# A change to a kernel

A Trainium2 kernel in raw Bass. Each change is traced through the code before it is run; then its result is given, and at the end why.

## The inputs

From the reference program:

~~~python
D_MODEL = 1024
BATCH = 1
SEQ = 256
DEPTH = 2
MIX_WIDTH = D_MODEL
ATTN_HEADS = 8
HEAD_DIM = 64
ATTN_WIDTH = ATTN_HEADS * HEAD_DIM
DILATED_PATTERNS = ((128, 1), (512, 4), (2048, 16))
QUERY_BLOCK = 128
ROPE_THETA = 500000.0
ROPE_DIM = HEAD_DIM // 4
POOL_WINDOWS = (2, 4, 8, 16)
POOL_GROUPS = len(POOL_WINDOWS)
POOL_WIDTH = MIX_WIDTH - ATTN_WIDTH
POOL_GROUP_DIM = POOL_WIDTH // POOL_GROUPS
AB_IN_WIDTH = 3 * ATTN_WIDTH + POOL_WIDTH
SGU_CHUNK = 128
SGU_GROUPS = 8
SGU_WIDTH = MIX_WIDTH
SGU_GROUP_DIM = SGU_WIDTH // SGU_GROUPS
PEER_HEADS = 8
PEER_N_KEYS = 128
PEER_EXPERTS = PEER_N_KEYS * PEER_N_KEYS
PEER_TOPK = 16
PEER_QUERY_DIM = 256
PEER_HALF_DIM = PEER_QUERY_DIM // 2
PEER_TOKEN_BLOCK = 512
N_EVEN = (DEPTH + 1) // 2
N_ODD = DEPTH // 2
RMS_EPS = 1e-6
NEG_INF = -1e30
kernel_name = "hybrid_dilated_pool_sgu_peer_encoder"
_drawn_inputs = setup_inputs
def setup_inputs(seed: int = 0) -> dict:
    key = jax.random.key(seed)
    ks = jax.random.split(key, 20)
    f32 = jnp.float32
    def nrm(k, shape, scale):
        return jax.random.normal(k, shape, f32) * scale
    return {
        "x": nrm(ks[0], (BATCH, SEQ, D_MODEL), 1.0),
        "norm_mix": 1.0 + nrm(ks[1], (DEPTH, D_MODEL), 0.02),
        "norm_ffn": 1.0 + nrm(ks[2], (DEPTH, D_MODEL), 0.02),
        "norm_final": 1.0 + nrm(ks[3], (D_MODEL,), 0.02),
        "ab_w_in": nrm(ks[4], (N_EVEN, D_MODEL, AB_IN_WIDTH), D_MODEL ** -0.5),
        "ab_w_out": nrm(ks[5], (N_EVEN, MIX_WIDTH, D_MODEL), MIX_WIDTH ** -0.5),
        "pool_w": nrm(ks[6], (N_EVEN, POOL_GROUPS, POOL_GROUP_DIM, POOL_GROUP_DIM), POOL_GROUP_DIM ** -0.5),
        "pool_scale": 1.0 + nrm(ks[7], (N_EVEN, POOL_WIDTH), 0.02),
        "c_w_in": nrm(ks[8], (N_ODD, D_MODEL, 2 * SGU_WIDTH), D_MODEL ** -0.5),
        "c_norm": 1.0 + nrm(ks[9], (N_ODD, SGU_WIDTH), 0.02),
        "c_w_s": nrm(ks[10], (N_ODD, SGU_GROUPS, SGU_CHUNK, SGU_CHUNK), SGU_CHUNK ** -0.5),
        "c_b_s": 1.0 + nrm(ks[11], (N_ODD, SGU_GROUPS, SGU_CHUNK), 0.02),
        "c_w_out": nrm(ks[12], (N_ODD, SGU_WIDTH, D_MODEL), SGU_WIDTH ** -0.5),
        "peer_w_q": nrm(ks[13], (DEPTH, D_MODEL, PEER_HEADS * PEER_QUERY_DIM), D_MODEL ** -0.5),
        "peer_sub_keys": nrm(ks[14], (DEPTH, PEER_HEADS, 2, PEER_N_KEYS, PEER_HALF_DIM), PEER_HALF_DIM ** -0.5),
        "peer_w_down": nrm(ks[15], (DEPTH, PEER_EXPERTS, D_MODEL), D_MODEL ** -0.5),
        "peer_w_up": nrm(ks[16], (DEPTH, PEER_EXPERTS, D_MODEL), PEER_HEADS ** -0.5),
    }
def setup_inputs(seed=0):
    import zlib
    import numpy as np
    out = dict(_drawn_inputs(seed))
    spreads = {}
    factors = {}
    for name, (base, spread) in spreads.items():
        noise = np.random.default_rng([zlib.crc32(name.encode()), seed]).standard_normal(out[name].shape)
        drawn = base * np.exp(spread * noise) if base else spread * noise
        out[name] = __import__('jax').numpy.asarray(drawn.astype(out[name].dtype))
    for name, factor in factors.items():
        out[name] = (out[name] * factor).astype(out[name].dtype)
    return out
~~~

## The kernel

This version passes the check below. Parts that the changes do not touch are left out, as marked.

~~~python
from contextlib import ExitStack
import numpy as np
import concourse.bass as bass
from concourse import mybir
F32 = mybir.dt.float32
F32R = mybir.dt.float32r
I32 = mybir.dt.int32
U32 = mybir.dt.uint32
ALU = mybir.AluOpType
ACT = mybir.ActivationFunctionType
AX = mybir.AxisListType
P = 128
LAYERS = 2
SEQ = 256
TILES = SEQ // P
DM = 1024
DC = DM // P
# ... lines 18 to 20 left out
HALF = DM // 2
# ... lines 22 to 27 left out
GROUPS = 8
RH = 8
HALVES = 2 * RH
KEYS = 128
TOPK = 16
# ... lines 33 to 35 left out
BLOCKS = KEYS
# ... lines 37 to 39 left out
TOK = 4
SPARSE = 64
MORE = 32
DENSE_FROM = SPARSE + MORE
DENSE = SEQ - DENSE_FROM
PARTS = P // MORE
PICKS = RH * TOPK // 2
EXPERTS = KEYS * KEYS
# ... lines 48 to 53 left out
ROWS = PICKS + MORE
GATHERS = 2 * ROWS
# ... lines 56 to 63 left out
IDS_AT = 77
TAKE_AT = 26
PIECES, PIECE_AT = 4, (18, 21, 24, 26)
MORE_AT, MORE_TAKE_AT, MORE_GATES_AT = 28, 33, 40
# ... lines 68 to 70 left out
SLOTS = len(DOWN_BANKS)
G_TO = G_FROM + TGROUPS
ONES_FROM, ROWS_AT, ONES = 12, 8, 432
# ... lines 74 to 79 left out
def row_of(n):
    if SPARSE_FIRST <= n < EARLY:
        return True, n - SPARSE_FIRST
    if n >= ROWS - MORE_LAST:
# ... lines 84 to 90 stand in the diff
    filled, last, uses = [0] * RING, [None] * RING, []
    for n in range(LAYERS * GATHERS):
        q = n % GATHERS
# ... lines 94 to 96 left out
        last[slot] = n
    return uses
UP_RAW = 16
UP_CYCLES = (BLOCKS - UP_RAW) // UP_RAW
LAST_FROM, TURNED = BLOCKS - UP_RAW // 2, 4
FIRST_FILLS, RAW_FILLS = UP_CYCLES + 2, UP_CYCLES
# ... lines 103 to 108 stand in the diff
POOLED_FIRST = ((0, 1), (1, 1), (0, 0), (1, 0))
LAST_ORDER = ((BY_TILE, POOLED_FIRST, BY_HALF), (BY_TILE, BY_HALF, BY_HALF))
# ... lines 111 to 116 left out
WS_AT = 2048
# ... lines 118 to 131 left out
GF_AT = 13312
EXTRA_AT, EXTRA_SOON = 4608, 4
assert EXTRA_AT + EXTRA_SOON * DM <= QT_AT and EXTRA_AT + EXTRA * DM <= G_FROM * DENSE
assert all(WIDE + DOWN_RAW + k <= (EXTRA_AT + k * DM) // DENSE for k in range(EXTRA))
RING_AT = BLOCKS * DENSE
SC_AT = (RING_AT, RING_AT - HALVES * KEYS - (24 + RH) * CAND)
# ... lines 138 to 143 stand in the diff
assert HN_AT + DM <= SCALES_AT and SCALES_AT + DENSE + TILES * P <= BLOCKS * SEQ and FIRST_SCALES <= DENSE_FROM
UPT_AT = 14336
# ... lines 146 to 150 left out
assert BS_AT + GROUPS <= SMALL_FREE_AT * DENSE and GF_AT + DM <= GF_FREE_AT * DENSE
ONES_PIECES = -(-(SC_AT[1] - G_FROM * DENSE) // ONES)
assert ONES_FROM + RAW + ONES_PIECES < IDS_AT
# ... lines 154 to 160 stand in the diff
            return ctx.enter_context(nc.sbuf_tensor(name, shape, dt))
        def sem(name):
            return ctx.enter_context(nc.semaphore(name))
        arena = sb("arena", [P, BLOCKS * SEQ], F32)
        xs = sb("xs", [P, TILES, DM], F32)
        ret = sb("ret", [P, DC * SEQ], F32)
# ... lines 167 to 182 left out
        ident = consts[:, 0:P]
        gam = consts[:, P:].rearrange("p (n c) -> p n c", c=DC)
        iota = sb("iota", [P, P], F32)
# ... lines 186 to 189 left out
        primed = sb("primed", [P, 1], F32)
        rinv = sb("rinv", [P, 3, TILES], F32)
        rtmp = sb("rtmp", [P, TILES], F32)
# ... lines 193 to 199 stand in the diff
            v = arena[:, start:start + size]
            if len(dims) == 1:
                return v
            names = "abcd"[:len(dims)]
            return v.rearrange(f"p ({' '.join(names)}) -> p {' '.join(names)}",
                               **{k: d for k, d in zip(names, dims)})
        H = at(0, BLOCKS, DENSE)
# ... lines 207 to 214 left out
        poolm = at(POOLM_AT, TILES, len(WINDOWS), SEQ)
        pooledT = at(POOLED_AT, len(WINDOWS), SEQ)
        ws = at(WS_AT, GROUPS, P)
# ... lines 218 to 225 stand in the diff
        scores = [at(SC_AT[t], HALVES * KEYS) for t in range(TILES)]
        tops = TILES * HALVES * TOPK
# ... lines 228 to 234 left out
        gff = at(GF_AT, DM)
# ... lines 236 to 239 left out
        up_pairs = [low_rows[:, :, :], operand_rows[:, :, :],
                    at(RING_AT + UP_RING * DM, 2, DM), spare[:, :, :],
                    raw[:, 0:2, :], raw[:, 2:4, :], w_raw[:, 0:2, :], w_raw[:, 2:4, :]]
        def up_raw(j):
# ... lines 244 to 249 stand in the diff
        more_index = ret[:, IDX_AT + PICKS:IDX_AT + ROWS].bitcast(U32)
        row_hid, more_hid = ret[:, HID_AT:HID_AT + PICKS], ret[:, HID_AT + PICKS:HID_AT + ROWS]
        both_hid = ret[:, HID_AT:HID_AT + ROWS]
# ... lines 253 to 260 stand in the diff
        def tile_psum(t, k):
            return ps[:, 2 * k + 1 - t, :]
        i1T, i2T, gT = ret[:, 0:SEQ], ret[:, SEQ:2 * SEQ], ret[:, 2 * SEQ:3 * SEQ]
        best = ret[:, BEST_AT:BEST_AT + TILES * P].rearrange("p (t h k) -> p t h k", t=TILES, h=RH)
        cif = ret[:, CIF_AT:CIF_AT + TILES * P].rearrange("p (t n) -> p t n", t=TILES)
        idf = ret[:, IDF_AT:IDF_AT + TILES * P].rearrange("p (t n) -> p t n", t=TILES)
# ... lines 267 to 285 left out
        consts_loaded, tabs_loaded = sem("consts_loaded"), sem("tabs_loaded")
# ... lines 287 to 292 left out
        up_full = [sem(f"up_full{p}") for p in range(UP_PAIRS)]
# ... lines 294 to 309 left out
        q_summed, qT_sb, sc_psum, sc_sb = sem("q_summed"), sem("qT_sb"), sem("sc_psum"), sem("sc_sb")
        best_done, gexp_done, idg_done, idg_psum = (
# ... lines 312 to 318 stand in the diff
        hid_done = sem("hid_done")
        up_summed, upT_zero, upT_done, tiles_psum = sem("up_summed"), sem("upT_zero"), sem("upT_done"), sem("tiles_psum")
        hT_done = sem("hT_done")
        oh1_pool, oh1_equal, oh1_act, oh2_done = sem("oh1_pool"), sem("oh1_equal"), sem("oh1_act"), sem("oh2_done")
        g_mm, gmul_done = sem("g_mm"), sem("gmul_done")
# ... lines 324 to 330 stand in the diff
                for j in range(slots):
                    body(i * slots + j, j)
# ... lines 333 to 356 left out
        def _(sp):
            for l in range(LAYERS):
# ... lines 359 to 362 left out
                if l == 0:
                    for s in range(RAW):
                        if s < 2:
                            ks = slice(s * HALF, (s + 1) * HALF)
                            sp.dma_start(xs[:, :, ks], x_d[:, :, ks]).then_inc(x_loaded[s], 16)
                        sp.dma_start(raw[:, s, :], wm_d[l, s]).then_inc(raw_full[s], 16)
                    sp.dma_start(tab, tab_d).then_inc(tabs_loaded, 16)
                    sp.dma_start(pscale[:, :], pscale_d).then_inc(tabs_loaded, 16)
                    sp.dma_start(iota[:, :], iota_d).then_inc(tabs_loaded, 16)
                def load_mix(b, s):
                    load(wm_d, b, wlo_pool, l * MIX_BLOCKS + b - RAW + 1, s)
# ... lines 374 to 380 stand in the diff
                    sp.dma_start(poolw, poolw_d).then_inc(pool_tabs_loaded, 16)
                else:
                    sp.wait_ge(w_used, l * LAYER)
                    sp.dma_start(ws, ws_d).then_inc(sgu_loaded, 16)
                    sp.dma_start(bs, bs_d).then_inc(sgu_loaded, 16)
                    sp.dma_start(cnorm, cnorm_d).then_inc(sgu_loaded, 16)
                blocks(sp, load_mix, 3 * RAW, 5 * RAW)
                sp.dma_start(gff, gff_d[l]).then_inc(gff_loaded, 16)
                blocks(sp, load_mix, 5 * RAW, 6 * RAW)
                sp.dma_start(subk, subk_d[l]).then_inc(subk_loaded, 16)
                blocks(sp, load_mix, 6 * RAW, 8 * RAW)
                sp.wait_ge(w_used, l * LAYER + Q_FROM)
                def load_extra(b, k):
                    sp.dma_start(extra[k], wd_d[l, b]).then_inc(extra_full[k], 16)
# ... lines 395 to 469 left out
            for t, k in ((0, 0), (1, 0), (1, 1)):
                ks = slice(k * HALF, (k + 1) * HALF)
                if t == 0:
                    sp.wait_ge(scaled_act, k + 1)
                else:
                    sp.wait_ge(hn_done, TILES * LAYERS + k + 1)
                sp.dma_start(out_d[:, t, ks], hn[:, t, ks]).then_inc(out_stored, 16)
            sp.wait_ge(out_stored, 16 * QUARTERS)
        @block.gpsimd
        def _(pool):
            for l in range(LAYERS):
# ... lines 481 to 489 left out
                def gather(q):
                    s, _, last = uses[q + l * GATHERS]
                    if last is not None:
                        pool.wait_ge(row_used, last + 1)
                    if IN_FLIGHT <= q < ROWS:
                        slot, filled, _ = uses[q - IN_FLIGHT + l * GATHERS]
                        pool.wait_ge(row_full[slot], 16 * (filled + 1))
                    table = rows_d if q < ROWS else up_rows_d
                    more, j = row_of(q) if q < ROWS else up_row_of(q - ROWS)
                    if q < ROWS and more and j == 0:
                        pool.wait_ge(more_taken, l + 1)
                    if q < ROWS and not more and j % (PICKS // PIECES) == 0:
                        pool.wait_ge(picks_taken, 2 * (PIECES * l + j // (PICKS // PIECES) + 1))
                    index = (more_index if more else row_index)[:, j:j + 1]
                    nc.gpsimd.indirect_dma_start(
                        ring[s], None, table, bass.IndirectOffsetOnAxis(ap=index, axis=0)
                    ).then_inc(row_full[s], 16)
                for b in range(MIX_BLOCKS):
                    if b == Q_FROM + 5:
                        pool.wait_ge(gff_loaded, 16 * (l + 1))
                        pool.wait_ge(hn_done, TILES * (l + 1))
                        nc.gpsimd.tensor_tensor(gff, gff, hn[:, 0, :], ALU.mult).then_inc(hng_done, 1)
                    low_part(b, b % RAW, first=l == 0 and b < WLO)
                def build_first(g):
                    if g > 1:
                        pool.wait_ge(g_mm, g - 1 + l * TGROUPS)
                    for k in range(POOL_TOK):
                        t = token_of(g) + k
                        nc.gpsimd.tensor_scalar(oh1g[:, g % 2, k, :], iota[:, :], i1T[:, t:t + 1], gT[:, t:t + 1],
                                                ALU.is_equal, ALU.mult).then_inc(oh1_pool, 1)
# ... lines 520 to 533 left out
            for k in range(2):
                ks = slice(k * HALF, (k + 1) * HALF)
# ... lines 536 to 539 left out
        def _(act):
# ... lines 541 to 546 left out
            def norm_stats(src, junk, ready, base, order=((0, 0), (0, 1), (1, 0), (1, 1))):
                norms[0] += 1
                for i, (t, k) in enumerate(order):
                    ks = slice(k * HALF, (k + 1) * HALF)
# ... lines 551 to 577 left out
            for l in range(LAYERS):
# ... lines 579 to 685 left out
                def take_queries(f):
                    for i in range(4 * f, 4 * f + 4):
# ... lines 688 to 691 left out
                        nc.scalar.activation(qT[:, 2 * i:2 * i + 2, :],
                                             ps[:, i, :].rearrange("p (c t) -> p c t", t=SEQ),
                                             ACT.Copy).then_inc(qT_sb, 1)
# ... lines 695 to 701 left out
                for i in range(8):
                    act.wait_ge(sc_psum, 8 * l + i + 1)
                    nc.scalar.activation(scores[i // 4][:, i % 4 * 512:(i % 4 + 1) * 512], ps[:, i, :], ACT.Copy,
                                         scale=rinv[:, 2, i // 4:i // 4 + 1]).then_inc(sc_sb, 1)
# ... lines 706 to 708 left out
                def activate_hidden(b):
                    act.wait_ge(w_used, b + 1 + l * LAYER + MIX_BLOCKS)
                    part = down_psum(b % SLOTS)
# ... lines 712 to 718 stand in the diff
                    nc.scalar.activation(arena[:, first:first + size],
                                         ident[:, 0:1].to_broadcast([P, size]), ACT.Copy, scale=0.0,
                                         bias=1.0).then_inc(ones_done, 1)
                def take_picks(i):
                    act.wait_ge(pair_found, PIECES * l + i + 1)
                    for half in range(2):
                        here, size = slice(half * SPARSE, (half + 1) * SPARSE), PICKS // PIECES
                        first = half * PICKS + i * size
                        nc.scalar.activation(row_index[here, i * size:(i + 1) * size],
                                             idf[0:SPARSE, 0, first:first + size], ACT.Copy,
                                             bias=float(l * EXPERTS)).then_inc(picks_taken, 1)
                def take_gates():
                    act.wait_ge(idg_done, TILES * l + 1)
                    for half in range(2):
# ... lines 733 to 741 stand in the diff
                        act.wait_ge(more_gates_sb, 16 * PARTS * (l + 1))
                    if g > 1:
                        act.wait_ge(g_mm, g - 1 + l * TGROUPS)
                    for k in range(TOK):
                        t = token_of(g) + k
                        nc.scalar.activation(oh2[:, g % 2, k, :], iota[:, :], ACT.Abs, scale=-1.0,
                                             bias=i2T[:, t:t + 1]).then_inc(oh2_far, 1)
# ... lines 749 to 754 left out
                    nc.scalar.activation(oh2[:, g % 2], oh2[:, g % 2], ACT.Relu, scale=-1.0,
                                         bias=1.0).then_inc(oh2_done, 1)
                def load_between(b):
                    n = b + DOWN_RAW
                    if MORE_GATES_AT <= n < ALONE_FROM and n % 2:
                        j = n % DOWN_RAW
                        nc.scalar.dma_start(down_raw[j], wd_d[l, n]).then_inc(down_arrival(j, l)[0], 16)
                    elif n >= BLOCKS and n % 4 == 3:
                        p = (n - BLOCKS + UP_RAW // 2) // 2
                        nc.scalar.dma_start(up_pair(p), wu_d[l, p]).then_inc(up_full[p], 16)
# ... lines 765 to 768 left out
                for b in range(RAW, BLOCKS):
# ... lines 770 to 774 left out
                    (take_hidden if b - 2 < G_FROM else activate_hidden)(b - 2)
# ... lines 776 to 781 stand in the diff
                        take_gates()
                    if b == MORE_TAKE_AT:
                        take_more_picks()
                    if b == IDS_AT:
                        act.wait_ge(idg_done, TILES * (l + 1))
                        late = BLOCKS * DENSE - SC_AT[1]
                        nc.scalar.activation(arena[:, SC_AT[1]:BLOCKS * DENSE], ident[:, 0:1].to_broadcast([P, late]),
                                             ACT.Copy, scale=0.0, bias=1.0).then_inc(ones_done, 1)
# ... lines 790 to 794 left out
                act.wait_ge(row_used, l * GATHERS + ROWS)
# ... lines 796 to 798 left out
                def load_up_between(q, p):
                    if p % 2:
# ... lines 801 to 807 stand in the diff
                nc.scalar.activation(upT[:, :, 0:DENSE_FROM],
                                     ident[:, 0:1].unsqueeze(1).to_broadcast([P, DC, DENSE_FROM]), ACT.Copy,
                                     scale=0.0).then_inc(upT_zero, 1)
                if l + 1 < LAYERS:
# ... lines 812 to 817 stand in the diff
            act.wait_ge(row_used, LAYERS * GATHERS)
            norm_stats(xs, vn, x_ready, 8 * LAYERS - 4, order=((1, 0), (0, 0), (1, 1), (0, 1)))
            act.wait_ge(rinv_done, norms[0])
            for k in range(2):
                part = hn[:, 0, k * HALF:(k + 1) * HALF]
                act.wait_ge(scaled_pool, k + 1)
                nc.scalar.activation(part, part, ACT.Copy, scale=rinv[:, 0, 0:1]).then_inc(scaled_act, 1)
            act.wait_ge(scaled_act, 2)
            nc.scalar.dma_start(out_d[:, 0, HALF:], hn[:, 0, HALF:]).then_inc(out_stored, 16)
        @block.tensor
        def _(pe):
            def mm(out, lhsT, rhs, start=True, stop=True, shared=False):
                return nc.tensor.matmul(out, lhsT, rhs, start=start, stop=stop, skip_group_check=shared)
# ... lines 831 to 869 left out
            for l in range(LAYERS):
# ... lines 871 to 975 left out
                for b in range(Q_BLOCKS):
# ... lines 977 to 993 left out
                    def add(m, w, part, start=False, stop=False):
# ... lines 995 to 1029 left out
                def down(b):
                    slot, block_in = b % SLOTS, down_slot(b)
                    pe.wait_ge(*down_arrival(b, l))
                    if b < SLOTS:
                        pe.wait_ge(sc_sb, 8 * l + DOWN_BANKS[slot] + 1)
                    elif b - SLOTS < G_FROM:
                        pe.wait_ge(h_done, b - SLOTS + 1 + l * G_FROM)
                    else:
                        pe.wait_ge(hmul_done, b - SLOTS + 1 - G_FROM + l * (BLOCKS - G_FROM))
                    out = down_psum(slot)
                    for c in range(DC):
                        last = mm(out, block_in[:, c * P:(c + 1) * P], hT[:, c, :], c == 0, c == DC - 1)
                    last.then_inc(w_used, 1)
                def token_gates(g):
# ... lines 1044 to 1046 left out
                    if g > 1:
                        pe.wait_ge(gmul_done, g - 1 + l * TGROUPS)
# ... lines 1049 to 1068 stand in the diff
                                        ret[:, BEST_AT + t * P:BEST_AT + (t + 1) * P], ident[:, :])
                for t in range(TILES):
                    last = nc.tensor.transpose(ps[:, 5, SEQ + t * P:SEQ + (t + 1) * P], idf[:, t, :],
# ... lines 1072 to 1080 left out
                pe.wait_ge(hmul_done, (l + 1) * (BLOCKS - G_FROM) - 2)
                def up_bank(b, g, w, first=False, stop=False):
                    for i, c in enumerate(UP_BANKS[g]):
                        last = mm(up_psum(g)[:, i, :], w[:, c * P:(c + 1) * P], block_of(b), first and i == 0, stop,
                                  shared=True)
# ... lines 1086 to 1092 left out
                for b in range(UP_RAW):
                    if b == 2:
                        pe.wait_ge(hmul_done, (l + 1) * (BLOCKS - G_FROM))
# ... lines 1096 to 1104 left out
                def turn_back(g):
                    pe.wait_ge(upT_done, l * len(UP_BANKS) + g + 1)
                    for c in UP_BANKS[g]:
                        k, o = c // (DC // 2), c % (DC // 2) * P
# ... lines 1109 to 1116 stand in the diff
                for b in range(BLOCKS - TURNED, BLOCKS):
                    pe.wait_ge(*last_up_arrival(b, l))
                for g in range(len(UP_BANKS)):
                    for b in range(BLOCKS - TURNED, BLOCKS):
                        last = up_bank(b, g, up_raw(b - LAST_FROM), stop=b == BLOCKS - 1)
                        if g == len(UP_BANKS) - 1 and b < BLOCKS - 1:
                            last.then_inc(w_used, 1)
# ... lines 1124 to 1136 stand in the diff
            steps = [0]
            norms = [0]
            def step(ins):
                steps[0] += 1
                return ins.then_inc(dve_step, 1)
            def settle():
                dve.wait_ge(dve_step, steps[0])
            def norm_scale(kind):
# ... lines 1145 to 1147 left out
                nc.vector.scalar_tensor_tensor(total[:, :], sumsq[:, 0, :], DM * EPS, sumsq[:, 1, :],
                                               ALU.add, ALU.add).then_inc(total_done, 1)
# ... lines 1150 to 1156 left out
                nc.vector.scalar_tensor_tensor(r, rtmp[:, :], 1.5 * DM ** 0.5, r, ALU.add,
                                               ALU.mult).then_inc(rinv_done, 1)
                dve.wait_ge(rinv_done, norms[0])
            def norm_tokens(l):
                norm_scale(2)
                for t in range(TILES):
                    nc.vector.tensor_scalar(scale_rows[:, t, :], ident, 0.0, rinv[:, 2, t:t + 1], ALU.mult,
                                            ALU.add).then_inc(scale_rows_done, 1)
                for k in range(2):
                    ks = slice(k * HALF, (k + 1) * HALF)
# ... lines 1167 to 1172 left out
                dve.wait_ge(hng_done, l + 1)
                for c in range(DC):
                    o = c % 2 * SEQ + DENSE_FROM
                    nc.vector.scalar_tensor_tensor(hT[:, c, :], ps[:, 4 + HALF_BANKS[c // 2], o:o + DENSE],
                                                   gam[:, 2 * l + 1, c:c + 1], scales, ALU.mult,
                                                   ALU.mult).then_inc(hT_done, 1)
            hh_seen = [0]
            def split_chunks(chunks, bank_of, scale):
                for i, c in enumerate(chunks):
# ... lines 1182 to 1185 left out
                    if scale is None:
                        ins = nc.vector.tensor_tensor(hl[:, c, :], src, hh[:, c, :].bitcast(F32), ALU.subtract)
                    else:
                        ins = nc.vector.scalar_tensor_tensor(hl[:, c, :], src, scale(c),
# ... lines 1190 to 1194 left out
            def add_quarter(t, k, bank):
                part = xs[:, t, k * HALF:(k + 1) * HALF]
                nc.vector.tensor_tensor(part, part, ps[:, bank + 2 * t + k, :], ALU.add).then_inc(x_ready, 1)
            nc.vector.memset(primed[:, :], 0.0).then_inc(primed_set, 1)
            dve.wait_ge(consts_loaded, 16)
            for l in range(LAYERS):
                near, far = 4 * l, 4 - 4 * l
# ... lines 1202 to 1208 stand in the diff
                        summed = ps[:, 2 * t:2 * t + 2, :].rearrange("p b (h d) -> p (b h) d", d=HD)
                        s1, s2 = summed[:, :, 0:ROT], summed[:, :, ROT:2 * ROT]
                        cos = tab[:, 0, t, :].unsqueeze(1).to_broadcast([P, 2 * HEADS, ROT])
# ... lines 1212 to 1224 left out
                        nc.vector.tensor_tensor(qk[:, :, ROT:2 * ROT], rot[:, 1], s1, ALU.add).then_inc(rot_done, 1)
# ... lines 1226 to 1230 left out
                    def weigh(h):
# ... lines 1232 to 1235 left out
                        nc.vector.reduce_max(rowmax[:, h, :], probs[:, h, :].rearrange(
                            "p (t k) -> p t k", k=SEQ), AX.X, negate=True).then_inc(nmax_done, 1)
# ... lines 1238 to 1268 left out
                else:
# ... lines 1270 to 1274 left out
                    for i in range(QUARTERS):
                        t, k = divmod(i, 2)
                        dve.wait_ge(sgu_psum, i + 1)
                        bias = bs[:, 4 * k:4 * k + 4].unsqueeze(2).to_broadcast([P, 4, P])
# ... lines 1279 to 1281 left out
                    for i, (t, k) in enumerate(LAST_ORDER[l][1]):
                        ks = slice(k * HALF, (k + 1) * HALF)
                        dve.wait_ge(proj_sb, 12 + i + 1)
                        nc.vector.tensor_tensor(u_sb[:, t, ks], u_sb[:, t, ks], ps[:, near + 2 * t + k, :],
                                                ALU.mult).then_inc(gated_done, 1)
# ... lines 1287 to 1296 left out
                def top16(rows, t):
                    for r in range(0, len(rows), 8):
                        some = rows[r:r + 8]
                        for half in (slice(0, 8), slice(8, 16)):
# ... lines 1301 to 1304 left out
                            for vals, top, pos in some:
                                step(nc.vector.max_index(pos[:, half], top[:, half], vals))
                            if half.start == 0:
                                settle()
# ... lines 1309 to 1326 stand in the diff
                def dots(first, last):
                    for q in range(first, last):
                        wait_row(q)
                        row = ring[uses[q + l * GATHERS][0]]
                        more, j = row_of(q)
                        nc.vector.scalar_tensor_tensor(
                            row, row, 1.0, more_rows if more else h_rows, ALU.mult, ALU.mult,
                            accum_out=(more_hid if more else row_hid)[:, j:j + 1]).then_inc(row_used, 1)
                early = [0]
# ... lines 1336 to 1342 stand in the diff
                for t in range(TILES):
                    dve.wait_ge(sc_sb, 8 * l + 4 * (t + 1))
# ... lines 1345 to 1349 left out
                    if t == 0:
                        dve.wait_ge(sc_sb, 8 * (l + 1))
                        dve.wait_ge(hng_done, l + 1)
# ... lines 1353 to 1417 left out
                def gate(g, hiddens):
# ... lines 1419 to 1421 left out
                    part, gates = H[:, :, g * TOK:(g + 1) * TOK], ps[:, 5 + g % 2, :].rearrange("p (t i) -> p i t", t=TOK)
                    nc.vector.tensor_tensor(part, part, gates, ALU.mult).then_inc(gmul_done, 1)
                def hidden(b, gates=TGROUPS):
                    dve.wait_ge(h_psum, b - G_FROM + 1 + hiddens_before)
                    dve.wait_ge(gmul_done, gates + gates_before)
                    part = block_of(b)
                    nc.vector.tensor_tensor(part, part, down_psum(b % SLOTS), ALU.mult).then_inc(hmul_done, 1)
                def axpy(n):
                    q = ROWS + n
                    wait_row(q)
                    more, j = up_row_of(n)
# ... lines 1433 to 1436 left out
                    else:
                        dve.wait_ge(row_used, q + l * GATHERS)
                        ins = nc.vector.scalar_tensor_tensor(out, row, coef[:, j:j + 1], out, ALU.mult, ALU.add)
                    ins.then_inc(row_used, 1)
# ... lines 1441 to 1462 left out
                dve.wait_ge(g_mm, (l + 1) * TGROUPS)
# ... lines 1464 to 1473 stand in the diff
            norm_scale(0)
            dve.wait_ge(gfin_loaded, 16)
            for k in range(2):
                ks = slice(k * HALF, (k + 1) * HALF)
                nc.vector.scalar_tensor_tensor(hn[:, 1, ks], xs[:, 1, ks], rinv[:, 0, 1:2], cnorm[:, ks],
                                               ALU.mult, ALU.mult).then_inc(hn_done, 1)
def shape_tables():
# ... lines 1481 to 1490 left out
    for g, win in enumerate(WINDOWS):
        for t in range(SEQ):
            lo, hi = max(t - win // 2, 0), min(t + win - win // 2, SEQ)
            poolm[lo:hi, g, t] = 1.0 / (hi - lo)
# ... lines 1495 to 1506 stand in the diff
    from concourse import mybir as _mybir
# ... lines 1508 to 1513 left out
    half = DM // 2
# ... lines 1515 to 1517 left out
    arrays = {
# ... lines 1519 to 1535 left out
        "gff": _np.broadcast_to(a["norm_ffn"][:, None, :], (LAYERS, P, DM)),
        "rows": a["peer_w_down"].reshape(LAYERS * EXPERTS, DM),
# ... lines 1538 to 1544 stand in the diff
        arr = _np.ascontiguousarray(arrays[name])
        feeds[f"in_{name}"] = arr
# ... lines 1547 to 1552 left out
~~~

## The check

Each version is built for the chip and then run in the instruction-level simulator with its race detector on. The run must end, and the outputs must be finite and agree with the reference within bounds. A version can fail by a data race, a semaphore race, a deadlock, NaN or inf, wrong values, a read of memory that it has not written, or a refusal by the build. The simulator fills memory that was never written with NaN and refuses most reads of bytes that still belong to an earlier tile.

## Change 1, to the kernel above

~~~diff
--- before.py
+++ after.py
@@ -84,7 +84,7 @@
         return True, n - PICKS
     return False, n if n < EARLY else n - MORE + MORE_LAST
 def up_row_of(n):
-    return (True, n - PICKS) if n >= PICKS else (False, n)
+    return (True, n) if n < MORE else (False, n - MORE)
 def token_of(g):
     return DENSE_FROM + g * TOK
 def ring_uses():
@@ -103,6 +103,9 @@
 UP_BANKS = ((0, 1, 2), (3, 4), (5, 6), (7,))
 PAIRS, UP_PAIRS, LAST_PAIR = BLOCKS // 2, UP_RAW // 2, LAST_FROM // 2
 UP_EARLY = 2
+PARTS_AT, LAST_PART_AT = 5, 6
+PARTS_ADDED, LAST_PART_ADDED = 66, 80
+assert PARTS == 4 and MORE * 2 == SPARSE
 RING_PAIR, SPARE_PAIR, RAW_PAIRS = 2, 3, UP_PAIRS // 2
 BY_TILE = ((0, 0), (0, 1), (1, 0), (1, 1))
 BY_HALF = ((0, 0), (1, 0), (0, 1), (1, 1))
@@ -138,6 +141,7 @@
 EQ_AT = SC_AT[1] + HALVES * KEYS
 CD_AT = EQ_AT + 24 * CAND
 HT_AT = RING_AT + RING * DM
+assert HT_AT + 2 * DM <= BLOCKS * SEQ
 SCALES_AT, FIRST_SCALES = HT_AT + DC * DENSE, 96
 SCALE_PIECES = ((0, 0, DENSE_FROM, P), (P - DENSE_FROM, 1, 0, FIRST_SCALES - P + DENSE_FROM),
                 (SEQ, 1, FIRST_SCALES - P + DENSE_FROM, P))
@@ -154,7 +158,7 @@
 IDX_AT, HID_AT, GATE_AT = 768, 864, 960
 BEST_AT, CIF_AT, IDF_AT, CI_AT = 1024, 1280, 1536, 1792
 def build_trunk(nc, x_d, consts_d, gfin_d, tab_d, iota_d, lncount_d, poolm_d, poolw_d,
-                pscale_d, wm_d, ws_d, bs_d, cnorm_d, subk_d, wd_d, wu_d, gff_d, sel_d, rows_d, up_rows_d, out_d):
+                pscale_d, wm_d, ws_d, bs_d, cnorm_d, subk_d, wd_d, wu_d, gff_d, rows_d, up_rows_d, out_d):
     ctx = ExitStack()
     with ctx:
         def sb(name, shape, dt):
@@ -193,7 +197,6 @@
         stats = sb("stats", [P, 3, HEADS, TILES], F32)
         rowmax, rowsum, rowinv = stats[:, 0], stats[:, 1], stats[:, 2]
         gsum = sb("gsum", [P, 2 * TILES, RH], F32)
-        sel = sb("sel", [P, 4 * P + PARTS], F32)
         ps = ctx.enter_context(nc.psum_tensor("ps", [P, 8, 512], F32))
         def at(start, *dims):
             size = int(np.prod(dims))
@@ -218,8 +221,6 @@
         cnorm = at(CN_AT, DM)
         bs = at(BS_AT, GROUPS)
         tab = at(BS_AT, 2, TILES, ROT)
-        more_to, sparse_to, sparse_of, more_of = (sel[:, i * P:(i + 1) * P] for i in range(4))
-        part_of = sel[:, 4 * P:]
         hn = at(HN_AT, TILES, DM)
         qT = at(QT_AT, HALVES, SEQ)
         subk = at(SUBK_AT, HALVES, KEYS)
@@ -244,6 +245,7 @@
             return up_pairs[j // 2][:, j % 2, :]
         def up_pair(p):
             return up_pairs[p].rearrange("p b n -> p (b n)")
+        moved = [at(HT_AT + i * DM, DM) for i in range(2)]
         sums, more_sums = oh_buf[:, 0:DM], ret[:, BEST_AT:BEST_AT + DM]
         upT = at(UPT_AT, DC, SEQ)
         row_index = ret[:, IDX_AT:IDX_AT + PICKS].bitcast(U32)
@@ -253,8 +255,6 @@
         row_gate = ret[:, GATE_AT:GATE_AT + PICKS]
         more_gate = stats[:, 0:2].rearrange("p a h t -> p (a h t)")[:, 0:MORE]
         row_coef, more_coef = ret[:, 0:PICKS], ret[:, PICKS:ROWS]
-        more_found = ret[:, 0:MORE]
-        spread = ret[:, 2 * SEQ:2 * SEQ + P].rearrange("p (b j) -> p b j", j=MORE)
         h_rows = ps[:, 2:4, :].rearrange("p b n -> p (b n)")
         def up_psum(g):
             return ps[:, 4 + g, 0:len(UP_BANKS[g]) * DENSE].rearrange("p (c t) -> p c t", t=DENSE)
@@ -312,7 +312,7 @@
             sem("best_done"), sem("gexp_done"), sem("idg_done"), sem("idg_psum"))
         whi_done, wlo_pool, w_used = sem("whi_done"), sem("wlo_pool"), sem("w_used")
         h_done, h_psum, hmul_done = sem("h_done"), sem("h_psum"), sem("hmul_done")
-        gff_loaded, hng_done, h_rows_psum = sem("gff_loaded"), sem("hng_done"), sem("h_rows_psum")
+        gff_loaded, hng_done, h_rows_done = sem("gff_loaded"), sem("hng_done"), sem("h_rows_done")
         ones_done, picks_taken, gates_taken = sem("ones_done"), sem("picks_taken"), sem("gates_taken")
         row_full = [sem(f"row_full{s}") for s in range(RING)]
         row_used = sem("row_used")
@@ -324,7 +324,8 @@
         ids_split, oh2_far = sem("ids_split"), sem("oh2_far")
         pair_found = sem("pair_found")
         more_rows_sb, more_gates_sb = sem("more_rows_sb"), sem("more_gates_sb")
-        more_ids_psum, more_found_done, more_taken = sem("more_ids_psum"), sem("more_found_done"), sem("more_taken")
+        more_taken = sem("more_taken")
+        parts_moved, parts_added, sums_moved = sem("parts_moved"), sem("parts_added"), sem("sums_moved")
         dve_step = sem("dve_step")
         def blocks(eng, body, first, last, slots=RAW):
             with eng.Fori(first // slots, last // slots) as i:
@@ -374,7 +375,6 @@
                 blocks(sp, load_mix, RAW, 2 * RAW)
                 if l == 0:
                     sp.dma_start(lncount, lncount_d).then_inc(tabs_loaded, 16)
-                    sp.dma_start(sel[:, :], sel_d).then_inc(tabs_loaded, 16)
                 blocks(sp, load_mix, 2 * RAW, 3 * RAW)
                 if l == 0:
                     sp.dma_start(poolm, poolm_d).then_inc(pool_tabs_loaded, 16)
@@ -712,7 +712,7 @@
                     nc.scalar.activation(part, part, ACT.Gelu_apprx_tanh).then_inc(h_psum, 1)
                 def write_ones(i):
                     if i == 0:
-                        act.wait_ge(h_rows_psum, l + 1)
+                        act.wait_ge(h_rows_done, 2 * (l + 1))
                         act.wait_ge(more_rows_sb, 16 * PARTS * (l + 1))
                     first = G_FROM * DENSE + i * ONES
                     size = min(first + ONES, SC_AT[1]) - first
@@ -733,9 +733,16 @@
                         here, picks = slice(half * SPARSE, (half + 1) * SPARSE), slice(half * PICKS, (half + 1) * PICKS)
                         nc.scalar.activation(row_gate[here], bb[0:SPARSE, picks], ACT.Copy).then_inc(gates_taken, 1)
                 def take_more_picks():
-                    act.wait_ge(more_found_done, l + 1)
-                    nc.scalar.activation(more_index, more_found, ACT.Copy,
-                                         bias=float(l * EXPERTS)).then_inc(more_taken, 1)
+                    act.wait_ge(idg_done, TILES * l + 1)
+                    for i in range(PARTS):
+                        nc.scalar.activation(more_index[i * MORE:(i + 1) * MORE],
+                                             idf[SPARSE:DENSE_FROM, 0, i * MORE:(i + 1) * MORE], ACT.Copy,
+                                             bias=float(l * EXPERTS)).then_inc(more_taken, 1)
+                def take_rows():
+                    act.wait_ge(hng_done, l + 1)
+                    for half in range(2):
+                        nc.scalar.activation(h_rows[half * SPARSE:(half + 1) * SPARSE], gff[0:SPARSE],
+                                             ACT.Copy).then_inc(h_rows_done, 1)
                 def finish_one_hots(g):
                     if g == 0:
                         act.wait_ge(ids_split, l + 1)
@@ -776,6 +783,8 @@
                     load_between(b - 2)
                     if ONES_FROM + RAW <= b < ONES_FROM + RAW + ONES_PIECES:
                         write_ones(b - ONES_FROM - RAW)
+                    if b == ROWS_AT:
+                        take_rows()
                     if b in PIECE_AT:
                         take_picks(PIECE_AT.index(b))
                     if b == TAKE_AT:
@@ -801,7 +810,17 @@
                         act.wait_ge(w_used, l * LAYER + UP_FROM + 2 * q - UP_RAW + 2)
                         nc.scalar.dma_start(up_pair(p), wu_d[l, bass.ds(q, 1)].rearrange("b p n -> p (b n)")
                                             ).then_inc(up_full[p], 16)
-                blocks(act, load_up_between, UP_PAIRS, UP_PAIRS * UP_CYCLES, UP_PAIRS)
+                def move_part(i, to):
+                    nc.scalar.activation(to[SPARSE:DENSE_FROM], more_sums[i * MORE:(i + 1) * MORE],
+                                         ACT.Copy).then_inc(parts_moved, 1)
+                blocks(act, load_up_between, UP_PAIRS, UP_PAIRS * PARTS_AT, UP_PAIRS)
+                act.wait_ge(row_used, l * GATHERS + ROWS + MORE)
+                move_part(0, moved[0])
+                move_part(1, moved[1])
+                blocks(act, load_up_between, UP_PAIRS * PARTS_AT, UP_PAIRS * LAST_PART_AT, UP_PAIRS)
+                act.wait_ge(parts_added, l + 1)
+                move_part(3, moved[0])
+                blocks(act, load_up_between, UP_PAIRS * LAST_PART_AT, UP_PAIRS * UP_CYCLES, UP_PAIRS)
                 for p in range(RAW_PAIRS):
                     load_up_between(UP_PAIRS * UP_CYCLES + p, p)
                 act.wait_ge(w_used, l * LAYER + UP_FROM + UPT_FREE_AT)
@@ -812,6 +831,12 @@
                     for s in range(RAW):
                         high_part((l + 1) * LAYER + s, s, less=up_loads_short(l + 1), after_up=True)
                 for g, chunks in enumerate(UP_BANKS):
+                    if g == 2:
+                        act.wait_ge(row_used, (l + 1) * GATHERS)
+                        for k in range(2):
+                            ks = slice(k * HALF, (k + 1) * HALF)
+                            nc.scalar.activation(moved[0][0:SPARSE, ks], sums[SPARSE:P, ks],
+                                                 ACT.Copy).then_inc(sums_moved, 1)
                     act.wait_ge(up_summed, l * len(UP_BANKS) + g + 1)
                     nc.scalar.activation(upT[:, chunks[0]:chunks[-1] + 1, DENSE_FROM:], up_psum(g),
                                          ACT.Copy).then_inc(upT_done, 1)
@@ -1049,20 +1074,9 @@
                     for k in range(TOK):
                         last = mm(ps[:, 5 + g % 2, k * P:(k + 1) * P], oh2[:, g % 2, k, :], oh1g[:, g % 2, k, :])
                     last.then_inc(g_mm, 1)
-                for b in range(ROWS_AT):
-                    down(b)
-                pe.wait_ge(hng_done, l + 1)
-                pe.wait_ge(sc_sb, 8 * l + 4)
-                for k in range(2):
-                    last = mm(ps[:, 2 + k, :], sparse_of, gff[:, k * HALF:(k + 1) * HALF])
-                last.then_inc(h_rows_psum, 1)
-                for b in range(ROWS_AT, MORE_AT):
+                for b in range(IDS_AT):
                     down(b)
                 pe.wait_ge(sc_sb, 8 * (l + 1))
-                pe.wait_ge(idg_done, TILES * l + 1)
-                mm(ps[:, 5, 0:P], more_of, idf[:, 0, :]).then_inc(more_ids_psum, 1)
-                for b in range(MORE_AT, IDS_AT):
-                    down(b)
                 pe.wait_ge(idg_done, TILES * (l + 1))
                 for t in range(TILES):
                     nc.tensor.transpose(ps[:, 5, t * P:(t + 1) * P],
@@ -1109,8 +1123,7 @@
                         last = nc.tensor.transpose(tile_psum(1, k)[:, o:o + P], upT[:, c, P:SEQ], ident[:, :])
                         if c == DC - 1:
                             last.then_inc(w_used, 1)
-                        last = mm(tile_psum(0, k)[:, o:o + P], upT[:, c, 0:P], ident[:, :], o == 0, c == DC - 1,
-                                  shared=True)
+                        last = nc.tensor.transpose(tile_psum(0, k)[:, o:o + P], upT[:, c, 0:P], ident[:, :])
                         if o + P == HALF:
                             last.then_inc(tiles_psum, 1)
                 pe.wait_ge(upT_zero, l + 1)
@@ -1124,13 +1137,6 @@
                     last.then_inc(up_summed, 1)
                     if g:
                         turn_back(g - 1)
-                pe.wait_ge(row_used, (l + 1) * GATHERS)
-                for k in range(2):
-                    for of, part in ((sparse_to, sums), (more_to, more_sums)):
-                        last = mm(tile_psum(0, k), of, part[:, k * HALF:(k + 1) * HALF], False,
-                                  of is more_to and k == 0, shared=True)
-                    if k == 0:
-                        last.then_inc(tiles_psum, 1)
                 turn_back(len(UP_BANKS) - 1)
         @block.vector
         def _(dve):
@@ -1202,7 +1208,7 @@
                 split_chunks(range(DC), paired(far), lambda c: gam[:, 2 * l, c:c + 1])
                 norm_scale(0)
                 if l == 0:
-                    dve.wait_ge(tabs_loaded, 80)
+                    dve.wait_ge(tabs_loaded, 64)
                     for t in range(TILES):
                         dve.wait_ge(proj_sb, 2 * (t + 1))
                         qk = proj[:, t, 0:2 * 512].rearrange("p (h d) -> p h d", d=HD)
@@ -1309,18 +1315,6 @@
                                 for vals, top, pos in some:
                                     step(nc.vector.match_replace(vals, top[:, half], vals, LOWEST))
                             early_dot(t)
-                        if t and not found_rows[0]:
-                            find_more_rows()
-                            found_rows[0] = True
-                found_rows = [False]
-                def find_more_rows():
-                    dve.wait_ge(more_ids_psum, l + 1)
-                    step(nc.vector.tensor_tensor(spread, ps[:, 5, 0:P].rearrange("p (b j) -> p b j", j=MORE),
-                                                 part_of.unsqueeze(2).to_broadcast([P, PARTS, MORE]), ALU.mult))
-                    settle()
-                    nc.vector.reduce_sum(more_found, spread.rearrange("p b j -> p j b"),
-                                         AX.X).then_inc(more_found_done, 1)
-                    dve.wait_ge(more_found_done, l + 1)
                 def wait_row(q):
                     slot, filled, _ = uses[q + l * GATHERS]
                     dve.wait_ge(row_full[slot], 16 * (filled + 1))
@@ -1336,7 +1330,7 @@
                 def early_dot(t):
                     if t:
                         if not early[0]:
-                            dve.wait_ge(h_rows_psum, l + 1)
+                            dve.wait_ge(h_rows_done, 2 * (l + 1))
                             dve.wait_ge(more_rows_sb, 16 * PARTS * (l + 1))
                         dots(early_after(early[0] - 1), early_after(early[0]))
                         early[0] += 1
@@ -1464,10 +1458,40 @@
                 step(nc.vector.tensor_tensor(row_coef, row_hid, row_gate, ALU.mult))
                 step(nc.vector.tensor_tensor(more_coef, more_hid, more_gate, ALU.mult))
                 settle()
+                def add_to(tokens, part, k):
+                    ks = slice(k * HALF, (k + 1) * HALF)
+                    out = xs[tokens, 0, ks]
+                    settle()
+                    return step(nc.vector.tensor_tensor(out, out, part[tokens, ks], ALU.add))
+                sparse_tokens, more_tokens = slice(0, SPARSE), slice(SPARSE, DENSE_FROM)
                 for n in range(ROWS):
                     axpy(n)
+                    if n == PARTS_ADDED:
+                        dve.wait_ge(row_used, l * GATHERS + ROWS + MORE)
+                        dve.wait_ge(parts_moved, 3 * l + 2)
+                        for part in (more_sums, moved[0], moved[1]):
+                            add_to(more_tokens, part, 0)
+                            add_to(more_tokens, part, 1)
+                        settle()
+                        nc.vector.tensor_copy(rtmp[:, 0:1], rtmp[:, 0:1]).then_inc(parts_added, 1)
+                    if n == LAST_PART_ADDED:
+                        dve.wait_ge(parts_moved, 3 * (l + 1))
+                        add_to(more_tokens, moved[0], 0)
+                        add_to(more_tokens, moved[0], 1)
+                def add_sparse(k):
+                    add_to(sparse_tokens, sums, k)
+                    dve.wait_ge(sums_moved, 2 * l + k + 1)
+                    add_to(sparse_tokens, moved[0], k)
+                dve.wait_ge(row_used, (l + 1) * GATHERS)
+                add_sparse(0)
+                if l + 1 == LAYERS:
+                    add_sparse(1)
+                settle()
                 for i, (t, k) in enumerate(((1, 0), (0, 0), (1, 1), (0, 1))):
-                    dve.wait_ge(tiles_psum, 3 * l + min(i + 1, 3))
+                    if i == 2 and l + 1 < LAYERS:
+                        add_sparse(1)
+                        settle()
+                    dve.wait_ge(tiles_psum, 2 * l + i // 2 + 1)
                     part = xs[:, t, k * HALF:(k + 1) * HALF]
                     nc.vector.tensor_tensor(part, part, tile_psum(t, k), ALU.add).then_inc(x_ready, 1)
             dve.wait_ge(x_ready, 8 * LAYERS)
@@ -1495,12 +1519,8 @@
             poolm[t, g, t] -= 1.0
     poolm = poolm.reshape(TILES, P, len(WINDOWS), SEQ).transpose(1, 0, 2, 3)
     ones = np.ones((P, 1), f)
-    p, t = np.arange(P)[:, None], np.arange(P)[None, :]
-    own, more = t == p % SPARSE, t == SPARSE + p % MORE
-    part = t[:, :PARTS] == p // MORE
-    sel = np.concatenate([more, own, own.T, more.T, part], axis=1).astype(f)
     return {"tab": tab, "lncount": lncount, "poolm": poolm, "ident": np.eye(P, dtype=f),
-            "iota": ones * np.arange(P, dtype=f), "sel": sel}
+            "iota": ones * np.arange(P, dtype=f)}
 def kernel(**inputs):
     import numpy as _np
     import concourse.bacc as _bacc
@@ -1538,7 +1558,7 @@
         "up_rows": a["peer_w_up"].reshape(LAYERS * EXPERTS, DM),
     }
     order = ["x", "consts", "gfin", "tab", "iota", "lncount", "poolm", "poolw", "pscale",
-             "wm", "ws", "bs", "cnorm", "subk", "wd", "wu", "gff", "sel", "rows", "up_rows"]
+             "wm", "ws", "bs", "cnorm", "subk", "wd", "wu", "gff", "rows", "up_rows"]
     nc = _bacc.Bacc("TRN2", target_bir_lowering=False, num_devices=1)
     feeds, args = {}, []
     for name in order:
~~~

### Trace

1. Hunks in order.
- `up_row_of`: the 32 more rows now come first.
- New constants `PARTS_AT` 5, `LAST_PART_AT` 6, `PARTS_ADDED` 66, `LAST_PART_ADDED` 80.
- An assert on `HT_AT + 2 * DM`.
- `sel`, its DMA, views and input removed; `tabs_loaded` wait 80 to 64.
- `moved`: two [P, 1024] views at `HT_AT`.
- `more_found` and `spread` removed.
- `h_rows_psum` becomes `h_rows_done`, two increments per layer.
- `more_ids_psum` and `more_found_done` removed; `parts_moved`, `parts_added`, `sums_moved` added.
- ACT: `take_more_picks` now loops over `PARTS`; `take_rows`, `move_part` and the `sums` moves are new.
- PE: selection matmuls removed; tile 0 turned back by transposes; the final sums matmuls removed.
- DVE: `find_more_rows` removed; `add_to` and `add_sparse` added; `tiles_psum` counts changed.

2. `tabs_loaded`: four DMAs remain (tab, pscale, iota, lncount). 4 x 16 = 64 matches `dve.wait_ge(tabs_loaded, 64)`.

3. `take_rows` at b = 8 writes `h_rows` (banks 2 and 3), two halves of 64 partitions from `gff[0:SPARSE]`. PE used to wait for `sc_sb, 8 * l + 4` before writing there. Is that still covered? Banks 2 and 3 were last read by ACT's own score copies, each after `sc_psum`; PE's first `down` blocks wait on `sc_sb` past those copies, and ACT waits on `w_used` for these blocks before `take_rows`. PE's writes to those banks had finished before those copies. The gff value is covered by `act.wait_ge(hng_done, l + 1)`. ACT may write fp32 to PSUM.

4. Readers of `h_rows`: `early_dot` waits `h_rows_done, 2 * (l + 1)`: 2 for l = 0, 4 for l = 1. Two increments per layer give exactly 2 and 4. `write_ones` overwrites gff behind the same count, waited for in `write_ones(0)`. Both waits were updated along with the number of increments.

5. The same comparison for `more_taken`. Before: one activation, one increment per layer. After: `for i in range(PARTS)` writes `more_index[i * MORE:(i + 1) * MORE]` and each does `.then_inc(more_taken, 1)`. PARTS = 128 // 32 = 4, so the values are 1, 2, 3, 4 in layer 0 and 5 to 8 in layer 1.

6. The reader is Pool's `gather`: `if q < ROWS and more and j == 0: pool.wait_ge(more_taken, l + 1)`, then `index = more_index[:, j:j + 1]` over all 128 partitions. No hunk touches the gpsimd block, so the wait stays `l + 1`. Layer 0: the wait for 1 is met once partitions 0-31 are written; the activations for 32-63, 64-95 and 96-127 may still be running or unissued. Layer 1: the wait for 2 is already met by layer 0's count of 4, so it holds nothing, and Pool can gather with layer 0's indices or those bytes half rewritten.

7. Does another wait order Pool behind the remaining activations? The `picks_taken` waits cover `take_picks`, whose last piece is at b = 26, before `MORE_TAKE_AT` = 33. An ACT increment at b = 26 says nothing of b = 33. The `row_used` wait follows DVE dots of earlier rows, and the printed dots wait on `row_full`, `h_rows_done` and `more_rows_sb`, none of them after `take_more_picks`. The `row_full` wait in `gather` concerns Pool's own earlier DMAs. `row_of` puts some more rows early (`return True, n - SPARSE_FIRST`), and only j == 0 waits at all. Lines 481 to 489 are left out, but they stand before `gather`, outside its printed body, so nothing after its `more_taken` wait is hidden. The printed path leaves writes 1 to 3 of layer 0 and all four writes of layer 1 unordered with the index read.

8. Is ACT's order enough? The engines are unsynchronized and meet only through semaphores. Pool released by value 1 has only the first activation behind it, so the conflict on partitions 32-127 of `more_index` is unordered in layer 0, and on all partitions in layer 1.

9. `take_more_picks` reads `idf[SPARSE:DENSE_FROM, 0, ...]`, partitions 64-95, after `idg_done, TILES * l + 1`, the wait `take_gates` already uses at b = 26. Output starts 0, 32, 64 and 96 all lie on quadrant starts. No deadlock appears there.

10. Moved parts: ACT waits `row_used, l * GATHERS + ROWS + MORE`, met after DVE's first 32 axpys, which are now the more rows. It writes `moved[0]` and `moved[1]` at partitions 64-95, so `parts_moved` reaches 2, or 5 in layer 1; DVE waits `3 * l + 2`. Part 2 needs no move, because `more_sums` partitions 64-95 are already in place. `moved[0]` is reused only after `parts_added, l + 1`, whose increment follows a `settle()` over both adds of each part. The third move gives 3(l + 1), matching n = 80.

11. Could that interleaving hang? ACT's load loop splits at 40, 48 and 56 pairs. Its `row_used` wait needs axpys 0-31, which need no later ACT load; DVE's wait at n = 66 needs only the two moves. There is no cycle in the printed lines.

12. `moved` overlays hT and SCALES. Before the moves ACT has passed `row_used` for the axpys, DVE work that follows the gates, and loads waiting on `w_used` counts past the up blocks' start. PE's down matmuls that read hT precede those counts, and PE completes matmuls in order, which the Trainium skill's TensorE page states.

13. Tile sums: `turn_back` increments `tiles_psum` at c = 3 and c = 7, 2 per layer; DVE waits `2 * l + i // 2 + 1`: 1, 1, 2, 2, then 3, 3, 4, 4. The sparse half at partitions 64-127 is copied to `moved[0][0:64]` after all `row_used`, with `sums_moved` 2l + k + 1 waited for. Those counts match.

14. Ranking: the unchanged `more_taken, l + 1` beside four increments per layer is the fault. It exists in layer 0 on the first more gather and again in layer 1, where the wait is void. Stale or unconverted indices could give wrong rows or an out-of-bounds access, but the detector should report the unordered accesses to `more_index` first. The increments all come from one engine in order, so this is less a semaphore race than a data race. The forecast is a data race between ACT's `more_index` writes and Pool's indirect gather.

Verdict before the run: it fails with a data race (chance of passing: 4 in 100).

### Result

The version failed with a data race.

~~~text
RaceCondition: Single-core race (core 0)
READ(ret) without proper synchronization with prior op WRITE(ret) which is Activation instruction #189, but this READ is only synchronized with Activation instructions through #188.
Prior Instruction I-3668 : ACT Activation out=[dt.uint32@ret_set+66368:[[2048, 32], [1, 32]]] in=[dt.float32@ret_set+132640:[[2048, 32], [1, 32]], 0, 1, 0] func=ActivationFunctionType.Copy  update:S[more_taken]++1
Current Instruction I-1268 :  PL DMACopy out=[dt.float32@arena_set+28672:[[32768, 128], [1, 1024]]] in=[dt.float32@in_rows_set:[[1024, 32768], [1, 1024]], dt.uint32@ret_set+832:[[2048, 128], [1, 1]], R[Pool_last_index_1266]] queue=qPoolDynamic mode=Copy oob_is_err=True cce_op=AluOpType.bypass single_packet=False ant_dge_precooked=False  update:S[row_full8]+=16
  Fil
~~~

## Trying a fix

Steps 5 and 6 found it. `update:S[more_taken]` is the second of four activations: 66368 is 32 * 2048 + 832, partitions 32-63 of `more_index`. Pool's gather reads 128 partitions at 832, synchronized only through #188, because its wait stayed `l + 1`. It must count all `PARTS` increments per layer.

~~~diff
--- before.py
+++ after.py
@@ -498,5 +498,5 @@
                     more, j = row_of(q) if q < ROWS else up_row_of(q - ROWS)
                     if q < ROWS and more and j == 0:
-                        pool.wait_ge(more_taken, l + 1)
+                        pool.wait_ge(more_taken, PARTS * (l + 1))
                     if q < ROWS and not more and j % (PICKS // PIECES) == 0:
                         pool.wait_ge(picks_taken, 2 * (PIECES * l + j // (PICKS // PIECES) + 1))
~~~

The wait becomes 4 in layer 0 and 8 in layer 1, exactly the totals of `take_more_picks`, so every index write precedes the first gather of a more row. ACT's four activations need only `idg_done`, so the larger count adds no visible cycle. The printed counts of `picks_taken`, `h_rows_done`, `parts_moved`, `sums_moved` and `tiles_psum` agree. The risk is a fault hidden so far around the reuse of `moved` or the left-out branches of `axpy`. Chance of passing: 82 in 100.

The patched version passed the check.

The pass confirms that no race remains in either layer under the simulator, and that the moved parts, the left-out `axpy` branches and the final sums hold there; the patched version was not run on a chip. The patch cures the fault and gives up no safe overlap, since each gather reads all 128 partitions. No other printed place needs mending. Layer 1's void wait was never run alone.

## Why change 1 failed

The wait must count every increment that the gather depends on. The code gives the counts, four per layer against a wait for one, and the Trainium skill's overview states that engines order only through semaphores. ACT's queue is strict FIFO, so the fourth increment follows the fourth write. Before the change one activation wrote all of `more_index`, and its single increment covered it. A run on a chip could go wrong: in layer 0 Pool may read unfinished indices.

The trace in hindsight. The forecast was right and for the right cause. Steps 5 to 8 decided it, and the second piece named by the message lies inside the predicted "partitions 32-127". The counts of steps 2, 4, 10, 11 and 13 hold when recounted. Step 4's claim that `write_ones` overwrites gff depends on `G_FROM`, left out; step 12's ordering is partly inferred from left-out lines. The first run stopped early; the patched version passed, so the check found no fault in what steps 10 to 13 cover. Step 6's layer 1 claim follows from the counts but was not run by itself.

To carry over. When a change splits one producing instruction into several that each increment a semaphore, recount every wait on it, on whichever engine it stands: here the count per layer rose from 1 to 4 while the Pool wait stayed `l + 1`.
